# A change to a kernel

A Trainium2 kernel in raw Bass. Each change is traced through the code before it is run; then its result is given, and at the end why.

## The inputs

From the reference program:

~~~python
D_MODEL = 2048
BATCH = 1
SEQ = 256
DEPTH = 2
MLSTM_HEADS = 4
MLSTM_V_DIM = D_MODEL // (2 * MLSTM_HEADS)
MLSTM_QK_DIM = MLSTM_V_DIM // 2
MLSTM_CHUNK = 64
CONV_WIDTH = 4
HEAD_DIM = 64
ATTN_HEADS = D_MODEL // (2 * HEAD_DIM)
KV_HEADS = 4
WINDOW = 128
ATTN_BLOCK = WINDOW
D_FF = 4 * D_MODEL
NORM_EPS = 1e-6
N_MOD = 6
MLSTM_QK_W = MLSTM_HEADS * MLSTM_QK_DIM
MLSTM_V_W = MLSTM_HEADS * MLSTM_V_DIM
ATTN_Q_W = ATTN_HEADS * HEAD_DIM
ATTN_KV_W = KV_HEADS * HEAD_DIM
D_MIX = MLSTM_V_W + ATTN_Q_W
IN_SIZES = (MLSTM_QK_W, MLSTM_QK_W, MLSTM_V_W, MLSTM_V_W, MLSTM_HEADS, MLSTM_HEADS, ATTN_Q_W, ATTN_KV_W, ATTN_KV_W)
D_IN = sum(IN_SIZES)
N_A_LAYERS = DEPTH // 2
N_B_LAYERS = DEPTH - N_A_LAYERS
S5_WIDTH = D_MODEL
S5_GROUP = 16
S5_GROUPS = S5_WIDTH // S5_GROUP
S5_STATE = 64
DT_MIN = 1e-3
DT_MAX = 1e-1
FOX_HEAD_DIM = 128
FOX_HEADS = D_MODEL // FOX_HEAD_DIM
FOX_WIDTH = FOX_HEADS * FOX_HEAD_DIM
Q_BLOCK = 128
RMS_EPS = 1e-6
NEG_INF = -1e30
def setup_inputs(seed=0):
    out = dict(first_inputs(seed))
    for name, value in second_inputs(seed + 1).items():
        if name != "x":
            out[name + "_2"] = value
    return out
def setup_inputs(seed=0):
    import zlib
    import numpy as np
    out = dict(_drawn_inputs(seed))
    spreads = {}
    factors = {'conv_b': 8.0,
     'b_i': 8.0,
     'g_mlstm_head': 3.274,
     'norm_post_2': 3.005,
     's5_a_re_2': 8.0,
     's5_b_glu_2': 8.0,
     'kv_norm_2': 4.75}
    for name, (base, spread) in spreads.items():
        noise = np.random.default_rng([zlib.crc32(name.encode()), seed]).standard_normal(out[name].shape)
        drawn = base * np.exp(spread * noise) if base else spread * noise
        out[name] = jnp.asarray(drawn.astype(out[name].dtype))
    for name, factor in factors.items():
        out[name] = (out[name] * factor).astype(out[name].dtype)
    return out
~~~

## The kernel

This version passes the check below. Parts that the changes do not touch are left out, as marked.

~~~python
import numpy as np
from contextlib import ExitStack
import concourse.bass as bass
from concourse import mybir
F32 = mybir.dt.float32
F32R = mybir.dt.float32r
ALU = mybir.AluOpType
ACT = mybir.ActivationFunctionType
AX = mybir.AxisListType
P = 128
T = 256
KT = 16
D = 2048
BIG = -1e30
RING = 5
EPS = 1e-6
PRE_MIX, POST_MIX, PRE_MLP, POST_MLP, B_ADA, CONV_W, CONV_B, G_HEAD, G_ATT, SINK, GATE_B = (
    0, 16, 32, 48, 64, 160, 192, 200, 208, 216, 232)
PER_LAYER = 234
S5_PRE, S5_POST, S5_D, S5_BGLU, KV_G, FOX_PRE, FOX_POST, C_COL, KV_BF = (
    2 * PER_LAYER + n for n in (0, 16, 32, 48, 64, 80, 96, 112, 128))
N_PRM = 2 * PER_LAYER + 129
IDENT, NDIST, MASKT, MASKF, N_CST = 0, 128, 512, 640, 1024
SHIFT_A, SCALE_A, GATE_A, SHIFT_M, SCALE_M, GATE_M = range(6)
# ... lines 25 to 35 left out
N_IN, N_LAYER = 37, 37 + 16 + 128
J_IN = [0, N_LAYER]
J_OUT = [37, N_LAYER + 37]
J_MLP = [53, N_LAYER + 53]
J_U = 2 * N_LAYER
J_Z, J_GLU, J_Y2, J_KV = J_U + 16, J_U + 32, J_U + 48, J_U + 64
J_FOX = J_KV + 33
J_Y3 = J_FOX + 32
N_SLABS = J_Y3 + 16
def up_slab(l, j, n):
    return J_MLP[l] + 32 * j + n
def down_slab(l, j, n):
    return J_MLP[l] + 32 * j + 16 + n
# ... lines 49 to 54 stand in the diff
AFTER = ([8, 9, 10, 11, 12, 13, 14, 15, 16, 16, 17, 18, 19, 19, 20, 21, 22, 22, 23, 24, 25, 25, 26, 27, 28, 29, 30, 31,
          31, 32, 33, 33, 35, 36] + list(range(37, 51)) + spread(J_MLP[0] + 3, J_MLP[0] + 110, 82)
         + [J_IN[1] + n for n in (3, 4, 10, 15, 16, 18, 19, 24, 25, 29, 30, 31, 32, 33)]
         + [J_MLP[1] + n for n in (4, 6, 8)] + spread(J_MLP[1] + 19, J_MLP[1] + 31, 13))
TILES_AFTER = {}
for _i, _j in enumerate(AFTER):
    TILES_AFTER.setdefault(_j, []).append(32 + _i)
TURNS = [J_OUT[0], down_slab(0, 3, 0), J_OUT[1], down_slab(1, 3, 0), J_Y2, J_Y3]
SIDE = 3
# ... lines 64 to 69 left out
GROUPS = [slice(0, 1), slice(1, 2), slice(2, 4), slice(4, 8), slice(8, 12), slice(12, 16)]
POS, TILE_POS, OUT_POS, LOADS = {}, {}, [], []
def _slab_next(j):
    POS[j] = len(LOADS)
# ... lines 74 to 80 left out
for _j in range(RAMP, N_SLABS):
    _slab_next(_j)
    for _t in TILES_AFTER.get(_j, []):
# ... lines 84 to 88 left out
FREE_AT, _n = [], 0
for _kind, _j in LOADS:
    _n += _kind == "tile" or _kind == "slab" and _j not in DIRECT
    FREE_AT.append(_n)
BANK_OF = [j if j < RAMP else j % 3 for j in range(N_SLABS)]
HI_AT, _n = [], 0
# ... lines 95 to 100 stand in the diff
class Tally:
    def __init__(self, sem):
# ... lines 103 to 106 left out
def build(nc, d, out):
    ctx = ExitStack()
    with ctx:
# ... lines 110 to 112 left out
        def at(name, shape, off, dt=F32):
# ... lines 114 to 119 left out
        X = at("X", (KT, T), o); o += 16 * kb
        RAW = [at(f"raw{i}", (KT, 128), o + 8 * kb * i) for i in range(RING)]; o += 8 * kb * RING
        WH = [at(f"wh{i}", (KT, 128), o + 8 * kb * i, F32R) for i in range(2)]; o += 16 * kb
        WL = [at(f"wl{i}", (KT, 128), o + 8 * kb * i, F32R) for i in range(2)]; o += 16 * kb
        CST_AT = o
        CST = at("cst", (N_CST,), o); o += 4 * N_CST
        PRM = at("prm", (N_PRM,), o); o += (4 * N_PRM + 63) // 64 * 64
        MOD = at("mod", (12, 16), o); o += 768
        ONES = at("ones", (256,), o); o += 1024
        SM = at("sm", (96,), o); o += 384
        RS = at("rs", (T,), o); o += 1024
        SX = at("sx", (T,), o); o += 1024
        PK = at("pk", (16,), o, F32R); o += 64
        A0 = o
        HX = at("HX", (KT, 2, T), A0, F32R)
        M = A0 + 32 * kb
        assert M + 92 * kb <= top, (M + 92 * kb, top)
        def m(name, shape, off, dt=F32):
            return at(name, shape, int(M + off * kb), dt)
        BK = [psum(f"bk{i}") for i in range(8)]
        ident = CST[:, IDENT:IDENT + 128]
# ... lines 141 to 153 stand in the diff
        TMP, RSY, LN = [], [], []
        for i, off in enumerate((28, 28, 28, 28, 4, 4)):
            TMP.append(m(f"tmp{i}", (4, T), off))
            RSY.append(m(f"rsy{i}", (T,), off + 4))
            LN.append(m(f"ln{i + 1}", (T,), off + 5))
        QA = m("qa", (8, T), 0)
        KA = m("ka", (2, T), 8)
        VA = m("va", (2, T), 10)
        QM = m("qm", (4, T), 12)
        KM = m("km", (4, T), 16)
        VM = m("vm", (2, 1024), 20)
# ... lines 165 to 172 left out
        TV = [m(f"tv{i}", (T,), S0 + 4.25 + i) for i in range(2)]
        CT_ = [m(f"ev{i}", (T,), S0 + 6.25 + i) for i in range(2)]
        GI = m("gi", (T,), S0 + 8.25)
        GF = m("gf", (T,), S0 + 9.25)
        GT = m("gt", (T,), S0 + 10.25)
# ... lines 178 to 184 left out
        TA = [[m(f"ta{i}{j}", (384,), S0 + 19 + 3 * i + 1.5 * j) for j in range(2)] for i in range(2)]
        ASS = m("ass", (T,), S0 + 25)
# ... lines 187 to 190 left out
        YT = [m(f"yt{i}", (T,), 90 + i) for i in range(2)]
        UR = [m(f"ur{i}", (T,), 60 + i) for i in range(2)]
# ... lines 193 to 209 left out
        H = m("Hst", (2, 64, 65), 4)
# ... lines 211 to 214 left out
        U = m("u", (KT, T), 64.5)
# ... lines 216 to 222 left out
        KF = m("kf", (KT, T), 0)
# ... lines 224 to 229 left out
        CG = m("cg", (T,), 84)
        CN = m("cn", (T,), 85)
# ... lines 232 to 239 left out
        s_free = sem("s_free")
        s_hi, s_slab = sem("s_hi"), sem("s_slab")
        s_half = sem("s_half")
        s_ev = sem("s_ev")
        s_cst, s_prm, s_x, s_out = sem("s_cst"), sem("s_prm"), sem("s_x"), sem("s_out")
        s_a, s_v = sem("s_a"), sem("s_v")
# ... lines 246 to 249 left out
        s_xs, s_xsum, s_rx = sem("s_xs"), sem("s_xsum"), sem("s_rx")
        s_ysq, s_yg, s_y2 = sem("s_ysq"), sem("s_yg"), sem("s_y2")
        s_t1, s_yadd = sem("s_t1"), sem("s_yadd")
        s_ysum, s_ry, s_sx = sem("s_ysum"), sem("s_ry"), sem("s_sx")
        s_xn, s_xr, s_xh = sem("s_xn"), sem("s_xr"), sem("s_xh")
        s_hs, s_hh, s_hl = sem("s_hs"), sem("s_hh"), sem("s_hl")
        s_mod = sem("s_mod")
        s_vt, s_vd = sem("s_vt"), sem("s_vd")
        s_gd, s_ga, s_gt, s_ac = sem("s_gd"), sem("s_ga"), sem("s_gt"), sem("s_ac")
# ... lines 259 to 272 left out
        s_u2, s_uh, s_ul = sem("s_u2"), sem("s_uh"), sem("s_ul")
# ... lines 274 to 290 left out
        def bc(ap, n):
            return ap.rearrange("p (a t) -> p a t", a=1).to_broadcast([ap.shape[0], n, ap.shape[1]])
# ... lines 293 to 298 left out
        def tensor(e):
            release = {}
            def claim(b):
                if b in release:
                    e.wait_ge(release[b][0], release[b][1])
                return BK[b]
            def mm(o_, l_, r_, start, stop):
                return e.matmul(o_, l_, r_, start=start, stop=stop, skip_group_check=True)
# ... lines 307 to 323 left out
            def h_chunk(i):
                def first(k):
# ... lines 326 to 329 left out
            def c_everywhere():
                e.wait_ge(s_one, 1)
                e.wait_ge(s_c, 16)
                for b in range(4):
                    mm(BK[4 + b][:, :], ONES[0:1, 0:128], CROW[0:1, 512 * b:512 * b + 512], True, True).then_inc(s_crow, 1)
                    release[4 + b] = (s_cb0, b + 1)
            def ramp():
                banks = [claim(BANK_OF[r]) for r in range(RAMP)]
                for q in RAMP_STEPS:
                    for r in range(RAMP):
                        if q.start == 0:
                            e.wait_ge(s_rampw[r], 16)
                        for k in range(q.start, q.stop):
                            e.wait_ge(s_hf, k + 1)
                            c0 = 0 if k < 8 else T
                            last = mm(banks[r][:, c0:c0 + T], RAMPW[r][:, k, :], HF[:, k, :], k % 8 == 0, k % 8 == 7)
# ... lines 346 to 353 stand in the diff
                    e.wait_ge(s_raw[p_ % RING], 16 * (p_ // RING + 1))
                for q in GROUPS:
                    for r in range(SIDE):
# ... lines 357 to 365 stand in the diff
                e.wait_ge(s_ev, before(j, BANK_OF) + 1)
                e.wait_ge(s_raw[POS[j] % RING], 16 * (POS[j] // RING + 1))
                for k in range(KT):
                    c0 = 0 if k < 8 else T
                    last = mm(BK[BANK_OF[j]][:, c0:c0 + T], RAW[POS[j] % RING][:, k, :], h[:, k, :], k % 8 == 0,
                              k % 8 == 7)
                last.then_inc(s_slab, 1)
# ... lines 373 to 592 left out
            def s5_inputs(q):
# ... lines 594 to 599 left out
                for ri in range(2):
                    for i in range(4):
                        for w in range(4):
                            rows = slice(32 * w, 32 * w + 32)
# ... lines 604 to 608 left out
            def s5_outputs(q):
# ... lines 610 to 614 left out
                for n in range(3):
                    for w in range(4):
                        rows = slice(32 * w, 32 * w + 32)
# ... lines 618 to 620 left out
                for j in range(4):
                    for ri in range(2):
                        for w in range(4):
                            rows = slice(32 * w, 32 * w + 32)
                            c0 = 1024 * (q % 2) + 256 * ((j + 1) % 4) + 64 * w + 32 * ri
# ... lines 626 to 676 left out
            def f_values(h):
# ... lines 678 to 681 left out
                mm(bank[:, 128:256], VF[:, 1, v], tf[:, 256:384], False, True).then_inc(s_fv, 1)
                release[7] = (s_fo, h + 1)
            def fourth():
                side(4)
                for n in range(SIDE, 33):
                    slab(J_KV + n, hx, h_chunk(4) if n == SIDE else None)
                    if n >= 18:
                        kv_turned(n - 18)
# ... lines 690 to 696 stand in the diff
                        kv_turned(15)
# ... lines 698 to 716 left out
        def scalar(e):
            own = Tally(s_a)
            def act(o_, i_, f, **kw):
                return e.activation(o_, i_, f, **kw)
            def high(j):
                if j >= N_SLABS:
                    return
                e.wait_ge(s_raw[POS[j] % RING], 16 * (POS[j] // RING + 1))
                if before(j, PLACE_OF) >= 0:
                    e.wait_ge(s_slab, before(j, PLACE_OF) + 1)
                act(WH[PLACE_OF[j]][:, :, :], RAW[POS[j] % RING][:, :, :], ACT.Copy).then_inc(s_hi, 1)
            def next_high(j):
                if j in SPLIT:
                    high(SPLIT[j])
# ... lines 731 to 736 stand in the diff
                act(tmp, src, ACT.Ln, scale=1.0 / n, bias=eps).then_inc(s_a, own.up())
                e.wait_ge(s_a, own.n)
                act(dst, tmp, ACT.Exp, scale=-0.5).then_inc(done, 1)
            def x_rms_first():
                log_and_exp()
                for k in range(KT):
                    act(HF[:, k, :], X[:, k, :], ACT.Square).then_inc(s_xs, 1)
# ... lines 744 to 746 left out
            def to_h_first(c, shift):
                q = slice(4 * c, 4 * c + 4)
                for k in range(4 * c, 4 * c + 4):
                    e.wait_ge(s_hs, k + 1)
                    act(HF[:, k, :], HF[:, k, :], ACT.Identity, bias=shift[:, k:k + 1]).then_inc(s_hf, 1)
                e.wait_ge(s_hf, 4 * c + 4)
                act(HX[:, q, 0, :], HF[:, q, :], ACT.Copy).then_inc(s_hh, 1)
            def y_half(i, n, scale=1.0):
                if n >= 2:
                    e.wait_ge(s_yg, 16 * i + n - 1)
# ... lines 757 to 759 left out
            def y_parts(i, n, gg):
                y, ts = YT[n % 2][:, :], TS[n % 3] if n else TACC
                if i in (1, 3):
                    e.wait_ge(s_yt, 24 * (i - 1) + 32 + n + 1)
                else:
                    e.wait_ge(s_ev, TURNS[i] + n + 1)
                if n >= 4:
                    e.wait_ge(s_yadd, 14 * i + n - 3)
# ... lines 768 to 776 stand in the diff
            def y_rms(i):
# ... lines 778 to 806 stand in the diff
                    c = 10 * l + V_ORDER[kind, i]
                    if c >= 2:
                        e.wait_ge(s_vt, c - 1)
                    half(j, TV[c % 2][:, :])
# ... lines 811 to 828 left out
            def gates_first(l):
                gf, gt = GF[0:4, :], GT[0:4, :]
# ... lines 831 to 843 left out
            def att_exp(l, i):
# ... lines 845 to 848 left out
                for par in range(2):
# ... lines 850 to 855 left out
                    last = act(es[:, 2 * par:2 * par + 2], nm[:, 2 * par:2 * par + 2], ACT.Exp,
                               bias=PRM[:, at_:at_ + 1])
# ... lines 858 to 874 left out
            def v_copied(l, i):
                kind, n = SLABS[i]
                c = 10 * l + V_ORDER[kind, n]
                dst = (VA if kind == "va" else VM)[:, :, 128 * n:128 * n + 128]
                e.wait_ge(s_vt, c + 1)
                act(dst, BK[5][:, 0:256].rearrange("p (a f) -> p a f", a=2), ACT.Copy).then_inc(s_vd, 1)
            def att_out(l, i):
# ... lines 882 to 885 left out
                dst = TA[i % 2][0][:, 0:256] if i else ASS[:, :]
# ... lines 887 to 976 left out
            def up_half(l, j, n):
# ... lines 978 to 984 stand in the diff
            def down_half(l, j, n):
# ... lines 986 to 992 left out
            def s5_parameters(m):
# ... lines 994 to 1009 left out
                for n in range(4):
# ... lines 1011 to 1017 left out
                    if m in (b, b + 1):
                        rows, c = slice(64 * (m - b), 64 * (m - b) + 64), slice(16 * (m - b), 16 * (m - b) + 16)
# ... lines 1020 to 1058 left out
            def layer(l):
# ... lines 1060 to 1070 left out
                for n in range(16):
# ... lines 1072 to 1077 left out
                    next_high(J_OUT[l] + n)
                    if n:
# ... lines 1080 to 1086 stand in the diff
                        if n:
                            up_half(l, j, n - 1)
                        elif j:
# ... lines 1090 to 1095 left out
                    for n in range(16):
# ... lines 1097 to 1106 left out
                            e.wait_ge(s_kst, 48)
                        if j == 3 and n:
# ... lines 1109 to 1115 stand in the diff
                    e.wait_ge(s_xq, 4 * q + 8)
                for w in range(4):
                    gt = 4 * q + w
                    e.wait_ge(s_xq, gt + 1)
# ... lines 1120 to 1125 stand in the diff
            def z_tanh(n):
                if n:
                    e.wait_ge(s_zz, n)
                e.wait_ge(s_ev, J_Z + n + 1)
                act(ZT[:, :], Z[:, n, :], ACT.Tanh, scale=0.5).then_inc(s_zt, 1)
# ... lines 1131 to 1134 left out
            def glu_tanh(n):
                e.wait_ge(s_nb, 1)
                e.wait_ge(s_ev, J_GLU + n + 1)
                act(ZF[n % 2][:, :], ZF[n % 2][:, :], ACT.Tanh, scale=0.5, bias=NB[:, n:n + 1]).then_inc(s_gt2, 1)
            def glu_high(n):
                e.wait_ge(s_gg, n + 1)
                act(GO[:, n, 0, :], ZF[n % 2][:, :], ACT.Copy).then_inc(s_gh, 1)
            def third():
# ... lines 1143 to 1180 left out
                for n in range(16):
# ... lines 1182 to 1188 left out
                    next_high(J_Y2 + n)
                    if n:
# ... lines 1191 to 1201 stand in the diff
                    if v >= 2:
                        e.wait_ge(s_kt, v - 1)
                    half(J_KV + n, FV[v % 2][:, :])
            def f_gates():
# ... lines 1206 to 1210 left out
                act(cn, cn, ACT.Exp, scale=-1.0).then_inc(s_a, own.up())
                e.wait_ge(s_a, own.n)
                act(cn, cn, ACT.Ln, bias=1.0).then_inc(s_fa, 1)
# ... lines 1214 to 1225 left out
            def fz_tanh(n):
                if n >= 2:
                    e.wait_ge(s_zz, 16 + n - 1)
                e.wait_ge(s_ev, J_FOX + 16 + n + 1)
                act(FE[n % 2][:, :], ZZ[:, n, :], ACT.Tanh, scale=0.5).then_inc(s_fz, 1)
            def f_high(n):
                e.wait_ge(s_fg, n + 1)
                act(FO[:, n, 0, :], QF[:, n, :], ACT.Copy).then_inc(s_fh, 1)
            def fourth():
                to_h(4, PRM[:, KV_G:KV_G + 16])
                for n in range(33):
                    if n:
                        kv_half(n - 1)
                    next_high(J_KV + n)
                    if n == 2:
                        f_gates()
                kv_half(32)
# ... lines 1243 to 1249 stand in the diff
                    next_high(J_FOX + n)
                    if n >= 17:
# ... lines 1252 to 1256 left out
                for n in range(16):
# ... lines 1258 to 1264 left out
                    next_high(J_Y3 + n)
                    if n:
# ... lines 1267 to 1273 stand in the diff
                act(CTANH[:, 512 * b:512 * b + 512], BK[4 + b][:, :], ACT.Tanh, scale=0.5).then_inc(s_ct0, 1)
            e.wait_ge(s_one, 3)
# ... lines 1276 to 1282 left out
            e.wait_ge(s_hl, 4)
# ... lines 1284 to 1288 left out
        def vector(e):
            own, own4 = Tally(s_v), Tally(s_x8)
            def settled(ins):
                ins.then_inc(s_v, own.up())
                e.wait_ge(s_v, own.n)
            def tt(o_, a_, b_, op):
                return e.tensor_tensor(o_, a_, b_, op)
            def ts(o_, a_, s1, s2, op0, op1=None):
                if op1 is None:
                    return e.tensor_scalar(o_, a_, s1, None, op0)
                return e.tensor_scalar(o_, a_, s1, s2, op0, op1)
# ... lines 1300 to 1311 stand in the diff
                e.wait_ge(s_hi, HI_AT[j])
                w = PLACE_OF[j]
                tt(WL[w][:, :, :], RAW[POS[j] % RING][:, :, :], WH[w][:, :, :].bitcast(F32),
                   ALU.subtract).then_inc(s_free, 1)
# ... lines 1316 to 1320 left out
            def tile(t):
# ... lines 1322 to 1325 left out
                e.wait_ge(s_raw[place % RING], 16 * (place // RING + 1))
                stt(raw, raw, 0.5, CB[:, :], ALU.mult, ALU.mult, MOD[:, 6 * l + piece, k:k + 1]).then_inc(s_free, 1)
                if p > 1 and k == 15:
                    e.wait_ge(s_free, FREE_AT[place])
                    ended(p, slice(0, 16)).then_inc(s_mod, 1)
            def ended(p, q):
                l, piece = PIECES[p]
                col_ = MOD[:, 6 * l + piece, q]
                b0 = PER_LAYER * l + B_ADA + 16 * piece
# ... lines 1335 to 1339 left out
                if piece in (GATE_A, GATE_M):
                    settled(last)
                    g = PER_LAYER * l + (POST_MIX if piece == GATE_A else POST_MLP)
                    last = tt(col_, col_, PRM[:, g + q.start:g + q.stop], ALU.mult)
                return last
            def modulation(l, piece):
# ... lines 1346 to 1358 stand in the diff
                if i in (1, 3):
                    e.wait_ge(s_yt, 24 * (i - 1) + 32 + n + 1)
                else:
                    e.wait_ge(s_ev, TURNS[i] + n + 1)
# ... lines 1363 to 1370 left out
            def y_add(i, n):
                q = slice(0, 1 if i == 5 else 3)
                if i == 5:
                    e.wait_ge(s_yg, 16 * i + n + 1)
# ... lines 1375 to 1380 left out
            def y_slab(i, n):
                if n:
                    y_times_x(i, n - 1)
                if n >= 3:
                    y_add(i, n - 2)
# ... lines 1386 to 1433 stand in the diff
                gi, gf, gt = GI[0:4, :], GF[0:4, :], GT[0:4, :]
                ones = ONES[0:4, :]
                e.wait_ge(s_ga, 2 * l + 1)
                settled(stt(gf, gf, 0.0, gt, ALU.min, ALU.subtract))
                settled(e.tensor_tensor_scan(gt, ones, gf, 0.0, ALU.mult, ALU.add))
                settled(tt(gi, gi, gt, ALU.subtract))
                settled(e.tensor_tensor_scan(gf, ones, gi, 0.0, ALU.mult, ALU.max))
                ts(GR[0:4, 0, :], gf, -1.0, None, ALU.mult)
                tt(gt, gt, gf, ALU.add).then_inc(s_gd, 1)
            def mixer_joined(l, n):
# ... lines 1444 to 1449 stand in the diff
                    joined(J_IN[l] + n, CV[int(kind == "k")][:, 3:3 + T])
                elif kind == "os":
                    joined(J_IN[l] + n, OS[i % 4][:, :])
                else:
                    joined(J_IN[l] + n, (KA if kind == "ka" else QA)[:, i, :])
            def conv(l, i, s):
                cv, co = CV[s], CO[s][:, :]
                n = i + 4 * s
                w0, b0 = PER_LAYER * l + CONV_W + 4 * n, PER_LAYER * l + CONV_B + n
                e.wait_ge(s_ev, J_IN[l] + AT_SLAB["qk"[s], i] + 1)
# ... lines 1460 to 1465 left out
            def conv_gated(l, i, s):
                e.wait_ge(s_ct, 8 * l + 2 * i + s + 1)
                dst = KM if s else QM
# ... lines 1469 to 1560 left out
            def mixer_tasks(l, n):
# ... lines 1562 to 1594 left out
                if n == AT_SLAB["qa", 7] + 10:
                    att_normed(l)
# ... lines 1597 to 1604 stand in the diff
            def up_low(l, j, n):
                e.wait_ge(s_uh, 64 * l + 16 * j + n + 1)
                tt(HB[:, n, 1, :], UR[n % 2][:, :], HB[:, n, 0, :].bitcast(F32), ALU.subtract).then_inc(s_ul, 1)
            def down_joined(l, j, n):
                y, yt = Y1[:, n, :], YT[n % 2][:, :]
                joined(down_slab(l, j, n), yt if j == 3 else y)
                if j:
                    e.wait_ge(s_ev, down_slab(l, j, n) + 1)
                    tt(yt if j == 3 else y, y, yt, ALU.add).then_inc(s_yt, 1)
            def s5_parameters(n):
# ... lines 1615 to 1697 left out
                for k in range(3):
                    b = 40 + 16 * k
                    if b <= n < b + 4:
# ... lines 1701 to 1710 left out
                        else:
                            tt(re, CP[0][:, :, :], CP[1][:, :, :], ALU.add)
                            settled(tt(im, im, c1_, ALU.mult))
                            tt(im, im, CP[2][:, :, :], ALU.subtract).then_inc(s_cp, 1)
                for q in range(16):
                    if n == 91 + 2 * q:
                        e.wait_ge(s_abl, 80 * (q + 1))
                        tt(AQ[0][:, :, :, :].rearrange("p a r s -> p (a r) s"),
                           AH[:, :, :, :].rearrange("p a r s -> p (a r) s"), bc(BQ[:, 0, :], 6), ALU.mult)
                        settled(tt(AQ[1][:, :, :, :].rearrange("p a r s -> p (a r) s"),
                                   AH[:, :, :, :].rearrange("p a r s -> p (a r) s"), bc(BQ[:, 1, :], 6), ALU.mult))
                        if q:
# ... lines 1723 to 1728 stand in the diff
                        for i in range(RAMP):
# ... lines 1730 to 1743 left out
                for n in range(16):
# ... lines 1745 to 1748 left out
                    else:
# ... lines 1750 to 1756 stand in the diff
                            up_squared(l, j, n - 1)
                        elif j:
# ... lines 1759 to 1777 left out
                down_joined(l, 3, 15)
# ... lines 1779 to 1787 stand in the diff
                g = slice(8 * c, 8 * c + 8)
# ... lines 1789 to 1801 left out
            def scan(s):
# ... lines 1803 to 1812 left out
                dst = H[:, :, :, 2 * s + 2]
# ... lines 1814 to 1824 left out
            def split(q):
                e.wait_ge(s_gh, q + 1)
                tt(in_fours(HX[:, q, 1, :]), by_step(U[:, q, :]), in_fours(HX[:, q, 0, :].bitcast(F32)),
                   ALU.subtract).then_inc(s_gl, 1)
            def z_gated(n):
                e.wait_ge(s_zt, n + 1)
                stt(Z[:, n, :], ZT[:, :], 1.0, Z[:, n, :], ALU.add, ALU.mult).then_inc(s_zz, 1)
# ... lines 1832 to 1836 left out
            def glu_low(n):
                e.wait_ge(s_gh, 17 + n)
                tt(GO[:, n, 1, :], ZF[n % 2][:, :], GO[:, n, 0, :].bitcast(F32), ALU.subtract).then_inc(s_gl, 1)
            def third():
                for n in range(16):
                    if n:
                        u_joined(n - 1)
                    if n == 1:
                        e.wait_ge(s_slab, J_U + SIDE)
                        e.wait_ge(s_cb, 4)
                        e.memset(H[:, :, :, 0], 0.0).then_inc(s_h0, 1)
                    next_low(J_U + n)
                    if n == 5:
# ... lines 1850 to 1891 left out
                for n in range(16):
# ... lines 1893 to 1898 left out
                    else:
# ... lines 1900 to 1909 stand in the diff
                cg, cn = CG[0:16, :], CN[0:16, :]
                e.wait_ge(s_fa, 1)
                settled(stt(cg, cg, 0.0, cn, ALU.min, ALU.subtract))
                settled(e.tensor_tensor_scan(cn, ONES[0:16, :], cg, 0.0, ALU.mult, ALU.add))
# ... lines 1914 to 1918 left out
                tt(CNR[32:48, 256:384], cn[:, 0:128], CNR[0:16, 256:384].bitcast(F32), ALU.subtract).then_inc(s_fd, 1)
# ... lines 1920 to 1933 left out
            def f_probs(h):
# ... lines 1935 to 1939 left out
                ts(pf[:, 256:384], pf[:, 256:384], x4[:, 3:4], None, ALU.mult).then_inc(s_fp, 1)
# ... lines 1941 to 1946 left out
            def f_gated(n):
                e.wait_ge(s_fz, n + 1)
                stt(ZZ[:, n, :], FE[n % 2][:, :], 1.0, ZZ[:, n, :], ALU.add, ALU.mult).then_inc(s_zz, 1)
# ... lines 1950 to 1952 left out
            def f_low(n):
                e.wait_ge(s_fh, n + 1)
# ... lines 1955 to 1965 stand in the diff
                        f_scanned()
                    if 1 <= n <= 16:
                        scaled(n - 1, PRM[:, FOX_PRE:FOX_PRE + 16])
# ... lines 1969 to 2012 left out
            gs, sh = MOD[:, SCALE_A, :], MOD[:, SHIFT_A, :]
# ... lines 2014 to 2185 left out
        for off, name in ((PRE_MIX, "g_pre_mix"), (POST_MIX, "g_post_mix"), (PRE_MLP, "g_pre_mlp"),
                          (POST_MLP, "g_post_mlp")):
# ... lines 2188 to 2196 left out
    for off, v in ((S5_PRE, i["norm_pre_2"][0]), (S5_POST, i["norm_post_2"][0]), (S5_D, i["s5_d_2"][0]),
                   (S5_BGLU, i["s5_b_glu_2"][0]), (KV_G, i["kv_norm_2"]), (FOX_PRE, i["norm_pre_2"][1]),
                   (FOX_POST, i["norm_post_2"][1]), (C_COL, i["c"][0])):
# ... lines 2200 to 2236 left out
~~~

## The check

Each version is built for the chip and then run in the instruction-level simulator with its race detector on. The run must end, and the outputs must be finite and agree with the reference within bounds. A version can fail by a data race, a semaphore race, a deadlock, NaN or inf, wrong values, a read of memory that it has not written, or a refusal by the build. The simulator fills memory that was never written with NaN and refuses most reads of bytes that still belong to an earlier tile.

## Change 1, to the kernel above

~~~diff
--- before.py
+++ after.py
@@ -49,6 +49,7 @@
 PIECES = [(0, SCALE_A), (0, SHIFT_A), (0, GATE_A), (0, SCALE_M), (0, SHIFT_M), (0, GATE_M),
           (1, SCALE_A), (1, SHIFT_A), (1, GATE_A), (1, SCALE_M), (1, SHIFT_M), (1, GATE_M)]
 RAMP = 6
+WARM = 3
 RAMP_STEPS = [slice(0, 4), slice(4, 8), slice(8, 12), slice(12, 14), slice(14, 16)]
 def spread(first, last, n):
     return [first + (last - first) * i // (n - 1) for i in range(n)]
@@ -95,6 +96,10 @@
 for _j in range(N_SLABS):
     _n += _j not in DIRECT
     HI_AT.append(_n)
+HALF_AT, _n = [], 0
+for _j in range(N_SLABS):
+    _n += not any(_t + 16 <= _j < _t + 16 + SIDE for _t in TURNS[:-1])
+    HALF_AT.append(_n)
 PLACE_OF = [-1 if j in DIRECT else HI_AT[j] % 2 for j in range(N_SLABS)]
 def before(j, of):
     return max([i for i in range(max(0, j - 8), j) if of[i] == of[j]], default=-1)
@@ -141,13 +146,16 @@
         Xf = X[:, :, :]
         EPSC, TINY, MINUS_SINKS = SM[:, 0:1], SM[:, 1:2], SM[:, 4:36]
         XF = SM[:, 64:80]
+        WS = [SM[:, 2:3], SM[:, 3:4]]
         CROW = m("crow", (D,), 0)
         CB = m("cb", (D,), 80)
         CTANH = at("ctanh", (D,), A0)
         RAMPW = [m(f"rampw{r}", (KT, 128), off) for r, off in enumerate((12, 20, 28, 52, 60, 68))]
         HF = m("hf", (KT, T), 36)
-        SQ = m("sq", (KT, T), 60)
-        LN0 = m("ln0", (T,), 76)
+        SQ = m("sq", (KT, T + 1), 60)
+        SQT = SQ[:, :, 0:T]
+        LN0 = m("ln0", (T,), 77)
+        XN = [m(f"xn{i}", (KT, T), off) for i, off in enumerate((36, 36, 36, 12, 36))]
         TACC = at("tacc", (3, T), A0)
         TS = [at(f"ts{i}", (3, T), A0 + 3 * kb * (i + 1)) for i in range(3)]
         YU = at("yu", (KT, T), A0 + 16 * kb)
@@ -346,8 +354,14 @@
                 last.then_inc(s_slab, RAMP)
                 for r in range(3, RAMP):
                     release[r] = (s_ev, r + 1)
+            def kept_warm(b, n):
+                bank = claim(b)
+                for _ in range(n):
+                    mm(bank[:, 0:T], ONES[:, 0:128], ONES[:, :], True, True)
             def side(i):
                 j0 = TURNS[i] + 16
+                width = T + 1 if i < 3 else T
+                kept_warm(5, WARM)
                 e.wait_ge(s_ev, j0)
                 places = [POS[j0 + r] for r in range(SIDE)]
                 for p_ in places:
@@ -357,9 +371,8 @@
                         for k in range(q.start, q.stop):
                             if r == 0:
                                 e.wait_ge(s_xh, 16 * i + k + 1)
-                            c0 = 0 if k < 8 else T
-                            last = mm(BK[BANK_OF[j0 + r]][:, c0:c0 + T], RAW[places[r] % RING][:, k, :], SQ[:, k, :],
-                                      k % 8 == 0, k % 8 == 7)
+                            last = mm(BK[BANK_OF[j0 + r]][:, 0:width], RAW[places[r] % RING][:, k, :], SQ[:, k, 0:width],
+                                      k == 0, k == KT - 1)
                         if q.stop == KT:
                             last.then_inc(s_slab, 1)
             def unsplit(j, h):
@@ -690,7 +703,7 @@
                 for n in range(32):
                     if n < 2:
                         e.wait_ge(s_hs, 32)
-                        unsplit(J_FOX + n, SQ)
+                        unsplit(J_FOX + n, SQT)
                     else:
                         slab(J_FOX + n, hx, h_chunk(5) if n == 2 else None)
                     if n == 0:
@@ -731,6 +744,8 @@
             def half(j, dst, rows=slice(0, P), scale=1.0):
                 e.wait_ge(s_slab, j + 1)
                 act(dst, BK[BANK_OF[j]][rows, T:2 * T], ACT.Copy, scale=scale).then_inc(s_half, 1)
+            def by_turn(j):
+                return HALF_AT[j] == HALF_AT[j - 1]
             def log_and_exp():
                 e.preload_act_table_set("natural_log_exp_and_others")
             def rsqrt(dst, src, n, tmp, done, eps=EPSC):
@@ -768,9 +783,13 @@
                 act(ts[:, 0, :], y, ACT.Square).then_inc(s_ysq, 1)
                 if i < 5:
                     act(ts[:, 2, :], y, ACT.Square, scale=gg[:, n:n + 1]).then_inc(s_y2, 1)
+                if n == 15:
+                    y_rms(i)
                 act(YU[:, n, :], y, ACT.Copy, scale=gg[:, n:n + 1]).then_inc(s_yg, 1)
                 if n == 13:
                     log_and_exp()
+                if n == 14 and i < 5:
+                    high(TURNS[i] + 19)
             def modulation(l, piece):
                 e.wait_ge(s_mod, PIECES.index((l, piece)) - 1)
                 return MOD[:, 6 * l + piece, :]
@@ -778,29 +797,27 @@
                 e.wait_ge(s_ysum, i + 1)
                 rsqrt(RSY[i][:, :], BK[3][:, 0:T], D, LN[i][:, :], s_ry)
             def to_h(i, scale, shift=None):
-                e.wait_ge(s_ry, i + 1)
-                e.wait_ge(s_sx, i + 1)
-                rsqrt(RS[:, :], SX[:, :], D, LN[i][:, :], s_rx)
-                def chunk(c):
+                for g, q in enumerate(GROUPS):
+                    if g == 4:
+                        e.wait_ge(s_sx, i + 1)
+                        rsqrt(RS[:, :], SX[:, :], D, LN[i][:, :], s_rx)
+                    e.wait_ge(s_xn, 6 * i + g + 1)
+                    for k in range(q.start, q.stop):
+                        act(SQ[:, k, 0:T], X[:, k, :], ACT.Copy, scale=scale[:, k:k + 1]).then_inc(s_xh, 1)
+                for c in range(4):
                     q = slice(4 * c, 4 * c + 4)
-                    e.wait_ge(s_xh, 16 * i + 4 * c + 4)
-                    act(HX[:, q, 0, :], SQ[:, q, :], ACT.Copy).then_inc(s_hh, 1)
-                for g, q in enumerate(GROUPS):
-                    e.wait_ge(s_xr, 6 * i + g + 1)
-                    for k in range(q.start, q.stop):
-                        x = SQ[:, k, :]
-                        if shift is None:
-                            act(x, x, ACT.Copy, scale=scale[:, k:k + 1]).then_inc(s_xh, 1)
-                        else:
-                            act(x, x, ACT.Identity, scale=scale[:, k:k + 1], bias=shift[:, k:k + 1]).then_inc(s_xh, 1)
-                    if g >= 3:
-                        chunk(g - 3)
-                chunk(3)
-                high(TURNS[i] + 19)
-                e.wait_ge(s_hl, 4 * (i + 2))
+                    e.wait_ge(s_xr, 4 * i + c + 1)
+                    if shift is None:
+                        act(HX[:, q, 0, :], XN[i][:, q, :], ACT.Copy).then_inc(s_hh, 1)
+                    else:
+                        for k in range(q.start, q.stop):
+                            last = act(HX[:, k, 0, :], XN[i][:, k, :], ACT.Identity, bias=shift[:, k:k + 1])
+                        last.then_inc(s_hh, 1)
             def mixer_half(l, n):
                 kind, i = SLABS[n]
                 j = J_IN[l] + n
+                if by_turn(j):
+                    return
                 if kind == "gate":
                     half(j, GT[0:36, :], slice(0, 36))
                 elif kind in ("va", "v"):
@@ -978,7 +995,8 @@
                 c = 64 * l + 16 * j + n
                 if n >= 2:
                     e.wait_ge(s_ul, c - 1)
-                half(up_slab(l, j, n), UR[n % 2][:, :])
+                if not by_turn(up_slab(l, j, n)):
+                    half(up_slab(l, j, n), UR[n % 2][:, :])
             def up_high(l, j, n):
                 e.wait_ge(s_u2, 64 * l + 16 * j + n + 1)
                 act(HB[:, n, 0, :], UR[n % 2][:, :], ACT.Copy).then_inc(s_uh, 1)
@@ -1080,7 +1098,6 @@
                         y_parts(2 * l, n - 1, gate)
                 y_half(2 * l, 15)
                 y_parts(2 * l, 15, gate)
-                y_rms(2 * l)
                 to_h(2 * l, modulation(l, SCALE_M), modulation(l, SHIFT_M))
                 for j in range(4):
                     for n in range(16):
@@ -1109,7 +1126,6 @@
                             y_parts(2 * l + 1, n - 1, modulation(l, GATE_M))
                 down_half(l, 3, 15)
                 y_parts(2 * l + 1, 15, modulation(l, GATE_M))
-                y_rms(2 * l + 1)
             def s5_states(q):
                 c0 = 128 if q in (1, 3) else 0
                 if q in (0, 2):
@@ -1120,6 +1136,8 @@
                     act(H[:, :, gt, 1:65], BK[4 + w][:, c0:c0 + 128].rearrange("p (r s) -> p r s", r=2),
                         ACT.Copy).then_inc(s_hx, 1)
             def u_half(n):
+                if by_turn(J_U + n):
+                    return
                 e.wait_ge(s_slab, J_U + n + 1)
                 act(U[:, n, :].rearrange("p (j s) -> p j s", j=4),
                     BK[BANK_OF[J_U + n]][:, T:2 * T].rearrange("p (s j) -> p j s", j=4), ACT.Copy).then_inc(s_half, 1)
@@ -1191,11 +1209,10 @@
                         y_parts(4, n - 1, PRM[:, S5_POST:S5_POST + 16])
                 y_half(4, 15, 0.25)
                 y_parts(4, 15, PRM[:, S5_POST:S5_POST + 16])
-                y_rms(4)
             def kv_half(n):
-                if n == 0:
-                    half(J_KV, CN[0:16, :], slice(0, 16))
-                elif n <= 16:
+                if by_turn(J_KV + n):
+                    return
+                if n <= 16:
                     half(J_KV + n, KF[:, n - 1, :])
                 else:
                     v = n - 17
@@ -1243,7 +1260,7 @@
                 e.wait_ge(s_hs, 32)
                 for c in range(4):
                     q = slice(4 * c, 4 * c + 4)
-                    act(HX[:, q, 0, :], SQ[:, q, :], ACT.Copy).then_inc(s_hh, 1)
+                    act(HX[:, q, 0, :], SQT[:, q, :], ACT.Copy).then_inc(s_hh, 1)
                 for n in range(32):
                     if n:
                         qz_half(n - 1)
@@ -1267,7 +1284,6 @@
                         y_parts(5, n - 1, PRM[:, FOX_POST:FOX_POST + 16])
                 y_half(5, 15, 0.5)
                 y_parts(5, 15, PRM[:, FOX_POST:FOX_POST + 16])
-                y_rms(5)
             e.dma_start(Xf, d["x"]).then_inc(s_x, 16)
             for b in range(4):
                 e.wait_ge(s_crow, b + 1)
@@ -1300,12 +1316,25 @@
             def stt(o_, a_, s_, b_, op0, op1, sums=None):
                 return e.scalar_tensor_tensor(o_, a_, s_, b_, op0, op1, accum_out=sums)
             def joined(j, dst, scale=1.0):
-                e.wait_ge(s_half, j + 1)
+                e.wait_ge(s_half, HALF_AT[j])
                 ps = BK[BANK_OF[j]][:, 0:T]
                 if scale == 1.0:
                     tt(dst, ps, dst, ALU.add).then_inc(s_ev, 1)
                 else:
                     stt(dst, ps, scale, dst, ALU.mult, ALU.add).then_inc(s_ev, 1)
+            def from_turn(j, dst, rows=slice(0, P), shift=True):
+                e.wait_ge(s_slab, j + 1)
+                ps = BK[BANK_OF[j]]
+                if shift:
+                    n = dst.shape[0]
+                    e.tensor_copy(WS[0][0:n, :], ps[rows, T:T + 1])
+                return tt(dst, ps[rows, 0:T], RS[rows, :], ALU.mult)
+            def shifted(j, dst):
+                settled(from_turn(j, dst))
+                ts(dst, dst, WS[0], None, ALU.add).then_inc(s_ev, 1)
+            def low_part(j, q):
+                w = PLACE_OF[j]
+                return tt(WL[w][:, q, :], RAW[POS[j] % RING][:, q, :], WH[w][:, q, :].bitcast(F32), ALU.subtract)
             def low(j):
                 if j >= N_SLABS:
                     return
@@ -1346,13 +1375,21 @@
                 e.wait_ge(s_mod, PIECES.index((l, piece)) - 1)
                 return MOD[:, 6 * l + piece, :]
             def scaled(k, gs, first=False):
-                stt((HF if first else SQ)[:, k, :], X[:, k, :], gs[:, k:k + 1], RS[:, :], ALU.mult,
+                stt((HF if first else SQT)[:, k, :], X[:, k, :], gs[:, k:k + 1], RS[:, :], ALU.mult,
                     ALU.mult).then_inc(s_hs, 1)
             def h_chunk_low(i, c):
                 q = slice(4 * c, 4 * c + 4)
                 e.wait_ge(s_hh, 4 * (i + 1) + c + 1)
-                h = SQ if i >= 0 else HF
+                if 0 <= i < 3:
+                    for k in range(q.start, q.stop):
+                        last = stt(HX[:, k, 1, :], XN[i][:, k, :], shift(i)[:, k:k + 1], HX[:, k, 0, :].bitcast(F32),
+                                   ALU.add, ALU.subtract)
+                    last.then_inc(s_hl, 1)
+                    return
+                h = HF if i < 0 else SQT if i == 5 else XN[i]
                 tt(HX[:, q, 1, :], h[:, q, :], HX[:, q, 0, :].bitcast(F32), ALU.subtract).then_inc(s_hl, 1)
+            def shift(i):
+                return modulation((i + 1) // 2, SHIFT_A if i % 2 else SHIFT_M)
             def y_times_x(i, n):
                 if i == 5:
                     return
@@ -1386,48 +1423,70 @@
                 next_low(TURNS[i] + n)
                 if n == 15:
                     y_add(i, 14)
-            def x_new(i):
+            def x_new(i, taken=None):
                 y_times_x(i, 15)
                 rsy = RSY[i][:, :]
+                if i < 3:
+                    e.tensor_copy(SQ[:, :, T], shift(i))
+                if i < 5:
+                    e.wait_ge(s_hi, HI_AT[TURNS[i] + 19])
+                    low_part(TURNS[i] + 19, slice(0, 8))
                 e.wait_ge(s_ry, i + 1)
-                if i < 5:
-                    a = TMP[i][:, 0, :]
+                e.wait_ge(s_yg, 16 * i + 15)
+                def x_squares():
+                    a = TMP[i][:, 3, :]
+                    e.wait_ge(s_xn, 6 * i + 4)
                     e.wait_ge(s_xsum, i + 2)
                     settled(tt(a, BK[4][:, T:2 * T], rsy, ALU.mult))
                     settled(stt(a, BK[4][:, 0:T], 2.0, a, ALU.mult, ALU.add))
                     settled(tt(a, a, rsy, ALU.mult))
                     settled(tt(SX[:, :], SX[:, :], a, ALU.add))
                     ts(SX[:, :], SX[:, :], 0.0, None, ALU.max).then_inc(s_sx, 1)
-                else:
-                    e.wait_ge(s_yg, 16 * i + 16)
                 def renewed(g, q):
                     n = q.stop - q.start
                     tmp = TMP[i][:, 0:n, :]
                     if g:
                         e.wait_ge(s_xn, 6 * i + g)
+                    if g == 5:
+                        e.wait_ge(s_yg, 16 * i + 16)
                     settled(tt(tmp, YU[:, q, :], bc(rsy, n), ALU.mult))
                     tt(X[:, q, :], X[:, q, :], tmp, ALU.add).then_inc(s_xn, 1)
-                def normed(g, q):
+                def normed(c):
+                    q = slice(4 * c, 4 * c + 4)
                     e.wait_ge(s_rx, i + 2)
-                    e.wait_ge(s_xn, 6 * i + g + 1)
-                    tt(SQ[:, q, :], X[:, q, :], bc(RS[:, :], q.stop - q.start), ALU.mult).then_inc(s_xr, 1)
+                    e.wait_ge(s_xh, 16 * i + 4 * c + 4)
+                    tt(XN[i][:, q, :], SQ[:, q, 0:T], bc(RS[:, :], 4), ALU.mult).then_inc(s_xr, 1)
                 for g, q in enumerate(GROUPS):
+                    if g == 4 and i < 5:
+                        x_squares()
                     renewed(g, q)
-                    if i < 5:
-                        normed(g, q)
                 if i < 5:
+                    low_part(TURNS[i] + 19, slice(8, 16)).then_inc(s_free, 1)
+                    for c in range(4):
+                        normed(c)
                     for c in range(4):
                         h_chunk_low(i, c)
-                    low(TURNS[i] + 19)
+                        if c == 1:
+                            taken()
             def gate_taken(l):
                 j = J_IN[l] + AT_SLAB["gate", 0]
                 ps = BK[BANK_OF[j]]
                 gi, gf = GI[0:4, :], GF[0:4, :]
-                e.wait_ge(s_half, j + 1)
+                b0 = PER_LAYER * l + GATE_B
+                if l:
+                    e.wait_ge(s_slab, j + 1)
+                    for n, (rows, g) in enumerate(((slice(0, 4), gi), (slice(32, 36), gf))):
+                        e.tensor_copy(WS[n][0:4, :], ps[rows, T:T + 1])
+                        last = tt(g, ps[rows, 0:T], RS[rows, :], ALU.mult)
+                    last.then_inc(s_ev, 1)
+                    e.wait_ge(s_ev, j + 1)
+                    ts(gi, gi, WS[0][0:4, :], PRM[0:4, b0:b0 + 1], ALU.add, ALU.add)
+                    ts(gf, gf, WS[1][0:4, :], PRM[0:4, b0 + 1:b0 + 2], ALU.add, ALU.add).then_inc(s_gd, 1)
+                    return
+                e.wait_ge(s_half, HALF_AT[j])
                 tt(gi, ps[0:4, 0:T], GT[0:4, :], ALU.add)
                 tt(gf, ps[32:36, 0:T], GT[32:36, :], ALU.add).then_inc(s_ev, 1)
                 e.wait_ge(s_ev, j + 1)
-                b0 = PER_LAYER * l + GATE_B
                 ts(gi, gi, PRM[0:4, b0:b0 + 1], None, ALU.add)
                 ts(gf, gf, PRM[0:4, b0 + 1:b0 + 2], None, ALU.add).then_inc(s_gd, 1)
             def gates_scanned(l):
@@ -1444,6 +1503,9 @@
                 kind, i = SLABS[n]
                 if kind == "gate":
                     gate_taken(l)
+                elif l and n < SIDE:
+                    if n:
+                        shifted(J_IN[l] + n, TV[0][:, :])
                 elif kind in ("va", "v"):
                     joined(J_IN[l] + n, TV[V_ORDER[kind, i] % 2][:, :])
                 elif kind in ("q", "k"):
@@ -1597,8 +1659,23 @@
                 if n == N_IN - 2:
                     m_summed(l, 3)
                     att_low(l)
+            def up_taken(l, n):
+                j = up_slab(l, 0, n)
+                e.wait_ge(s_slab, j + 1)
+                if n == 2:
+                    e.wait_ge(s_ul, 64 * l + 1)
+                ps = BK[BANK_OF[j]]
+                e.tensor_copy(WS[n % 2], ps[:, T:T + 1])
+                tt(UR[n % 2][:, :], ps[:, 0:T], RS[:, :], ALU.mult).then_inc(s_ev, 1)
             def up_squared(l, j, n):
                 u = UR[n % 2][:, :]
+                if j == 0 and n < SIDE:
+                    if n:
+                        up_taken(l, n)
+                    e.wait_ge(s_ev, up_slab(l, j, n) + 1)
+                    settled(ts(u, u, WS[n % 2], 0.0, ALU.add, ALU.max))
+                    tt(u, u, u, ALU.mult).then_inc(s_u2, 1)
+                    return
                 joined(up_slab(l, j, n), u)
                 e.wait_ge(s_ev, up_slab(l, j, n) + 1)
                 stt(u, u, 0.0, u, ALU.max, ALU.mult).then_inc(s_u2, 1)
@@ -1723,6 +1800,11 @@
                             e.wait_ge(s_abk, 16 * q)
                         tt(ABT[:, :, 0, :], AQ[0][:, :, 0, :], AQ[1][:, :, 1, :], ALU.subtract)
                         tt(ABT[:, :, 1, :], AQ[1][:, :, 0, :], AQ[0][:, :, 1, :], ALU.add).then_inc(s_ab, 1)
+            def u_taken(n=0):
+                e.wait_ge(s_slab, J_U + n + 1)
+                u = U[:, n, :].rearrange("p (j s) -> p j s", j=4)
+                tt(u, BK[BANK_OF[J_U + n]][:, 0:T].rearrange("p (s j) -> p j s", j=4),
+                   RS[:, :].rearrange("p (s j) -> p j s", j=4), ALU.mult).then_inc(s_ev, 1)
             def layer(l):
                 for n in range(0 if l else RAMP, N_IN):
                     if l == 0 and n == RAMP:
@@ -1750,7 +1832,7 @@
                         joined(J_OUT[l] + n - 1, YT[(n - 1) % 2][:, :])
                     y_slab(2 * l, n)
                 joined(J_OUT[l] + 15, YT[1][:, :])
-                x_new(2 * l)
+                x_new(2 * l, lambda: up_taken(l, 0))
                 for j in range(4):
                     for n in range(16):
                         if n:
@@ -1779,9 +1861,13 @@
                 if l == 1:
                     e.wait_ge(s_ab, 16)
                     e.wait_ge(s_abk, 256)
-                x_new(2 * l + 1)
+                x_new(2 * l + 1, u_taken if l else lambda: shifted(J_IN[1], KA[:, 0, :]))
             def u_joined(n):
-                e.wait_ge(s_half, J_U + n + 1)
+                if n < SIDE:
+                    if n:
+                        u_taken(n)
+                    return
+                e.wait_ge(s_half, HALF_AT[J_U + n])
                 u = U[:, n, :].rearrange("p (j s) -> p j s", j=4)
                 tt(u, BK[BANK_OF[J_U + n]][:, 0:T].rearrange("p (s j) -> p j s", j=4), u, ALU.add).then_inc(s_ev, 1)
             def times_a4(c, first, n):
@@ -1900,10 +1986,10 @@
                         joined(J_Y2 + n - 1, YT[(n - 1) % 2][:, :], 0.25)
                     y_slab(4, n)
                 joined(J_Y2 + 15, YT[1][:, :], 0.25)
-                x_new(4)
+                x_new(4, f_taken)
             def f_taken():
-                e.wait_ge(s_half, J_KV + 1)
-                tt(CG[0:16, :], BK[BANK_OF[J_KV]][0:16, 0:T], CN[0:16, :], ALU.add).then_inc(s_ev, 1)
+                e.wait_ge(s_slab, J_KV + 1)
+                tt(CG[0:16, :], BK[BANK_OF[J_KV]][0:16, 0:T], RS[0:16, :], ALU.mult).then_inc(s_ev, 1)
                 e.wait_ge(s_ev, J_KV + 1)
                 ts(CG[0:16, :], CG[0:16, :], PRM[0:16, KV_BF:KV_BF + 1], None, ALU.add).then_inc(s_fd, 1)
             def f_scanned():
@@ -1955,11 +2041,11 @@
                 tt(FO[:, n, 1, :], QF[:, n, :], FO[:, n, 0, :].bitcast(F32), ALU.subtract).then_inc(s_fl, 1)
             def fourth():
                 for n in range(33):
-                    if n == 1:
-                        f_taken()
-                    elif 2 <= n <= 17:
+                    if 2 <= n <= 3:
+                        from_turn(J_KV + n - 1, KF[:, n - 2, :], shift=False).then_inc(s_ev, 1)
+                    elif 4 <= n <= 17:
                         joined(J_KV + n - 1, KF[:, n - 2, :])
-                    elif n:
+                    elif n > 1:
                         joined(J_KV + n - 1, FV[n % 2][:, :])
                     next_low(J_KV + n)
                     if n == 3:
~~~

### Trace

1. Hunks in order.
   - `WARM = 3`. `HALF_AT` counts slabs that are not side slabs.
   - `WS` takes SM columns 2 and 3. `SQ` grows to 257 columns per k, `SQT` is its 256-wide view, `LN0` moves to 77 KiB, and `XN` is placed at 36/36/36/12/36.
   - PE: `kept_warm` on bank 5. `side` makes one 16-step sum of width 257 or 256.
   - ACT: `by_turn` skips halves, `y_rms` and `high` move into `y_parts`, and `to_h` scales raw X and later reads `XN`.
   - DVE: `joined` waits on `HALF_AT`; new are `from_turn`, `shifted`, `low_part`, `up_taken` and `u_taken`. `x_new`, `gate_taken`, `f_taken` and `fourth` are rewritten.

2. Algebra. The old side operand was (x·scale·rs + shift). The new one is x·scale, with `SQ[:, :, T]` holding shift. The result W(x·scale) is multiplied by `RS` and column T is added. For i = 3, 4 there is no shift, and `u_taken`, `f_taken` and `shift=False` add none. `shift(0)` = (0, SHIFT_M), `shift(1)` = (1, SHIFT_A), `shift(2)` = (1, SHIFT_M), which match the `to_h` uses. In `up_squared`, max(u+ws, 0) is then squared, the same as max(u,0)·u.

3. Space. `SQ` takes 16·257·4 = 16448 bytes, from 60 KiB to 76.0625 KiB. `LN0` is at 77 and `CB` at 80, so neither is hit. `RAMPW[5]` ends at 76. The side output is 257·4 = 1028 bytes, inside one 2 KiB bank. `XN[3]` spans 12 to 28, just below `TMP[3]` at 28. `XN[0]` starts at 36, above LN's end at 34. The layouts of the S5 tables and HB are left out.

4. Column T before PE reads it. DVE issues `e.tensor_copy(SQ[:, :, T], shift(i))`, then `renewed` increments s_xn. ACT waits `6 * i + g + 1` and increments s_xh, and PE waits for that. The chain closes it. Older readers of 60 to 76 KiB: DVE has already passed the join of the turn's slab 15, so PE has finished those slabs.

5. Does `up_taken(l, 0)` overwrite SQ while PE still reads it for r = 1, 2? UR[0] is 60 to 61 KiB, which is SQ k = 0. The loops are `for q in GROUPS` then `for r in range(SIDE)`, so k = 0 of all three r precedes the last matmul of r = 0. The Trainium skill's tensor engine page states that matmuls complete in program order, so s_slab = j0+1 covers them. UR[1] touches k = 0, 1. U[0] at 64.5 is offset 4.5 KiB, k = 4; U[1] is k = 5 and U[2] is k = 6, 7. All are below 12. `scaled(0)` in `fourth` follows `f_taken`, which waits on s_slab J_KV+1, so it is covered the same way.

6. Half counts. For j0, j0+1, j0+2 `HALF_AT` stays flat and ACT returns early in `mixer_half`, `up_half`, `u_half` and `kv_half`. At j0+3 both go up by one. `by_turn(0)` compares 1 with the final total and is false. KV: n = 2, 3 fill KF 0, 1 with `from_turn`; n = 4 joins J_KV+3 into KF 2, where `kv_half(3)` wrote. For s_ev, slab j0 is counted by `taken()`, then j0+1 and j0+2 in order, and bank j0%3 is free for j0+3 after s_ev = j0+1.

7. Deadlock from the earlier `high(TURNS[i] + 19)`? It reuses the place of TURNS+14, since three direct slabs lie between. `y_half(i, 14)` or its down twin has already seen that slab done. The raw slot is five loads back, also TURNS+14: for turn 0 slab 56 reuses slab 51's slot, because the last tile of that stretch follows slab 50. DVE had to run low(51) for PE to finish it. DVE's wait `HI_AT[TURNS[i] + 19]` comes after, and `low_part` increments s_free once.

8. `y_rms` before the n = 15 s_yg. It needs s_ysum. DVE's last `y_add(i, 14)` in turn 5 waits 16i+15, already reached. The PE waits for the sums are left out. The s_ysq and s_y2 increments of n = 15 precede `y_rms`. Whether PE asks for s_yg 16i+16 in turn 5 is not visible. DVE reads YU groups 0 to 4 after 16i+15, and group 5 after 16i+16.

9. `x_squares` uses TMP slot 3, which `renewed(3)` also used. It waits `s_xn, 6 * i + 4`, and its last read of `a` is settled before `renewed(4)` writes. ACT waits for s_sx at g = 4, having needed only s_xn 1 to 4, so no cycle exists. PE's xsum comes before `side`, as the old `x_new` needed it before any s_xh.

10. XN and HX. `normed(c)` waits for s_xh 16i+4c+4 and s_rx. ACT waits for s_xr 4i+c+1, four per turn. HX overlaps YU, but `normed` follows all renewals, each `tmp` product being settled. The removed ACT wait on s_hl guarded SQ and UR. ACT's next result writes need slab j0+3, which needs every low chunk, or s_u2, which DVE issues after `x_new`. That closes it for the printed writes.

11. Scalars and operands. `WS` in `shifted` is copied before a settled product; in `up_taken` s_ev is awaited before the `ts`. UR[0] at n = 2 waits s_ul 64l+1; the old `up_half(2)` required the same value before DVE's join, so DVE issues that low earlier. `gate_taken` reads PSUM and RS both at partition 32, with one PSUM input. Its two pointer scalars are both fp32. `TV[0]` matches an even V_ORDER; the SLABS order is left out.

12. Is shift data ready? Tiles 64 to 79 make (0, SHIFT_M). Tile 79 follows slab 50, before `x_new(0)`. (1, SHIFT_A) is tiles 112 to 127; 162 tiles are loaded by J_MLP[0]+110. (1, SHIFT_M) ends at tile 175, in layer 1's input slabs. No self-wait blocks.

13. `kept_warm` calls `claim(5)`, so the last recorded reader of bank 5 is awaited, and later users come after it on PE. Nothing reads its result.

14. Weighing. No printed line yields a fault. The riskiest new access is the `UR[0]` or `U[0]` write over SQ while side slabs run; the group-major loop with `e.wait_ge(s_slab, j + 1)` closes it. Residual risks are the hidden PE sum waits and hidden buffers near 76 KiB. The forecast is that the version passes.

Verdict before the run: it passes the check (chance of passing: 80 in 100).

### Result

The version failed with a data race.

~~~text
RaceCondition: Single-core race (core 0)
WRITE(sm_63) without proper synchronization with prior op READ(sm_63) which is DVE instruction #1070, but this WRITE is only synchronized with DVE instructions through #1069.
Prior Instruction I-9234 : DVE TensorScalarPtr wait:S[s_v]>=96 out=[dt.float32@ka_109_set:[[512, 128], [1, 256]]] in=[dt.float32@ka_109_set:[[512, 128], [1, 256]], dt.float32@sm_63_set+2:[[96, 128], [1, 1]]] op0=AluOpType.add reverse0=False op1=AluOpType.bypass reverse1=False apply_transpose=False is_tensor_scalar_addr=False is_scalar_tensor_tensor=False is_tensor_tensor_scan=False negate_second_output=False  update:S[s_ev]++1
Current Instruction I-9254 : DVE TensorCopy wait:S[s_slab]>=183 out=[dt.float32@sm_63_set+2:[[96, 4], [1, 1]]] in=[dt.float32@bk2_set+256:[[512, 4], [1, 1]]] 
~~~

## Trying a fix

The write is a 4-row copy from bk2 into SM column 2, waiting for s_slab 183: `gate_taken(1)` copying into `WS[0]` for slab 182. The read, DVE #1070, is the closing `ts` of `shifted(J_IN[1], KA[:, 0, :])`. It increments s_ev, and DVE takes no wait on it before the copy; s_v 96 covers only the product, #1069. Step 11 checked write-to-read order, not reuse. The change's shared `WS` column set this off. The repair supplies a wait for s_ev 182, which that `ts` posts. The same slip follows in `gate_taken`: its `gi` add reads `WS[0]`, and slab 183 likely overwrites it through `shifted`. Likewise DVE's memset of `H` (from 4 KiB) meets `XN[3]` (12 to 28), last read by `h_chunk_low(3, 3)`; s_slab J_U+3 does not cover that.

~~~diff
--- before.py
+++ after.py
@@ -1475,4 +1475,6 @@
                 b0 = PER_LAYER * l + GATE_B
                 if l:
+                    e.wait_ge(s_ev, j)
+                    e.wait_ge(s_hl, 12)
                     e.wait_ge(s_slab, j + 1)
                     for n, (rows, g) in enumerate(((slice(0, 4), gi), (slice(32, 36), gf))):
@@ -1481,5 +1483,5 @@
                     last.then_inc(s_ev, 1)
                     e.wait_ge(s_ev, j + 1)
-                    ts(gi, gi, WS[0][0:4, :], PRM[0:4, b0:b0 + 1], ALU.add, ALU.add)
+                    settled(ts(gi, gi, WS[0][0:4, :], PRM[0:4, b0:b0 + 1], ALU.add, ALU.add))
                     ts(gf, gf, WS[1][0:4, :], PRM[0:4, b0 + 1:b0 + 2], ALU.add, ALU.add).then_inc(s_gd, 1)
                     return
@@ -1930,4 +1932,5 @@
                     if n == 1:
                         e.wait_ge(s_slab, J_U + SIDE)
+                        e.wait_ge(s_hl, 20)
                         e.wait_ge(s_cb, 4)
                         e.memset(H[:, :, :, 0], 0.0).then_inc(s_h0, 1)
~~~

The s_ev wait orders the reported pair, and the settled `gi` add frees `WS[0]` for slab 183. The s_hl counts are four per `h_chunk_low` round from i = -1: 12 after turn 1 and 20 after turn 3. All these increments are issued by DVE before the waits, so none can block. The remaining risk is another reuse in buffers whose places are left out, hidden so far by the early stop at layer 1. Chance of passing: 77 in 100.

The patched version passed the check.

The run confirms that the patched version passes the check; it was not run on a chip. No wait was tested alone, so the `H` race and a race on `WS[0]` at slab 183 stay unproven. `e.wait_ge(s_hl, 12)` follows the earlier `s_ev` increment on DVE, so it makes `e.wait_ge(s_ev, j)` redundant for the reported pair. The gate copy now waits for every low chunk of turn 1. The change's side sums, `WS` and `XN` are kept.

## Why change 1 failed

The deciding rule comes from the message: a write needs proper synchronization with the prior read, even when both stand on DVE. `settled` gives that synchronization for the product and not for the `ts` that reads the column last.

Before the change no such column existed: the shift was part of the side operand, and `joined` added a half that ACT had copied. `SQ` at 60 KiB also lay clear of `H`.

On a chip harm is unlikely (not run). The Trainium skill calls VectorE strict FIFO and measures stale data only for read-after-write, removed there by one intervening op. Eight `stt` from chunks 2 and 3 stand between this read and write.

The trace in hindsight. Step 11 stopped short: "`WS` in `shifted` is copied before a settled product" is true, but it tests only write before read. It never listed the next writer of `WS[0]`, though both accesses are printed.

Step 3 compared `XN[3]` only with `TMP[3]`. `H = m("Hst", (2, 64, 65), 4)` takes 33280 bytes, 4 to 36.5 KiB, so `e.memset(H[:, :, :, 0], 0.0)` lands on it. The patched version adds `e.wait_ge(s_hl, 20)` there. This is likely a second race of the same kind, but no run showed it. Step 10 closed the `s_hl` question without visiting `H`.

Step 5 misplaced slots: at 1028 bytes per k, U[0] touches k = 4, 5 and U[1] k = 5, 6. Its conclusion stands, since all are below 12.

Step 14 said "No printed line yields a fault", which is false. It also named the write over SQ as the riskiest access, while the fault lay in the `WS` column.

To carry over. When a change adds a small scratch column or moves a buffer in raw Bass, list every later writer of those bytes, same engine included. For each, find a wait on a semaphore that the last reader, or something ordered after it, increments, or an explicit drain that orders the two.
